# A change to a kernel

A Trainium2 kernel in raw Bass. Each change is traced through the code before it is run; then its result is given, and at the end why.

## The inputs

From the reference program:

~~~python
D_MODEL = 2048
BATCH = 1
SEQ = 256
DEPTH = 1
CTX_LEN = 256
GRID_W = 64
MIX_W = 2 * D_MODEL
SSD_W = MIX_W // 2
SSD_HEADS = 32
SSD_HEAD_DIM = SSD_W // SSD_HEADS
SSD_GROUPS = 8
SSD_STATE = 128
SSD_CHUNK = 128
CONV_W = 5
MLP_W = MIX_W - SSD_W
MLP_GROUPS = 16
MLP_GROUP_DIM = MLP_W // MLP_GROUPS
MLP_CHUNK = 128
GN = SSD_GROUPS * SSD_STATE
XBC_W = SSD_W + 2 * GN
DT_W = 2 * SSD_HEADS
IN_W = XBC_W + DT_W + SSD_W + 3 * MLP_W
EPS = 1e-6
DEPTH_2 = 2
N_EVEN = (DEPTH_2 + 1) // 2
N_ODD = DEPTH_2 // 2
A_HEAD_DIM = 64
A_HEADS = D_MODEL // 128
A_KV_HEADS = A_HEADS // 8
A_WIDTH = A_HEADS * A_HEAD_DIM
A_KV_WIDTH = A_KV_HEADS * A_HEAD_DIM
WINDOW = 128
A_BLOCK = 128
ROPE_THETA = 10000.0
B_HEAD_DIM = 128
B_HEADS = (D_MODEL // 2) // B_HEAD_DIM
B_WIDTH = B_HEADS * B_HEAD_DIM
B_CHUNK = 16
LB_FLOOR = 1e-30
C_HEAD_DIM = 128
C_HEADS = D_MODEL // C_HEAD_DIM
C_WIDTH = C_HEADS * C_HEAD_DIM
C_BLOCK = 128
EVEN_IN = sum(EVEN_SPLITS)
EVEN_MIX = A_WIDTH + B_WIDTH
def setup_inputs(seed=0):
    out = dict(first_inputs(seed))
    for name, value in second_inputs(seed + 1).items():
        if name != "x":
            out[name + "_2"] = value
    return out
def setup_inputs(seed=0):
    import zlib
    import numpy as np
    out = dict(_drawn_inputs(seed))
    spreads = {}
    factors = {'ctx': 4.622,
     'c_ctx': 4.426,
     'b_ada': 4.169,
     'g_post': 3.173,
     'conv_b': 8.0,
     'd_skip': 5.058,
     'g_ssd': 4.526,
     'g_v': 8.0,
     'b_s': 5.33,
     'g_mlp': 4.696,
     'ln_even_2': 4.652,
     'q_norm_a_2': 8.0,
     'k_norm_a_2': 8.0,
     'sinks_a_2': 7.825,
     'g_norm_b_2': 7.903,
     'ln_odd_2': 5.619}
    for name, (base, spread) in spreads.items():
        noise = np.random.default_rng([zlib.crc32(name.encode()), seed]).standard_normal(out[name].shape)
        drawn = base * np.exp(spread * noise) if base else spread * noise
        out[name] = __import__('jax').numpy.asarray(drawn.astype(out[name].dtype))
    for name, factor in factors.items():
        out[name] = (out[name] * factor).astype(out[name].dtype)
    return out
~~~

## The kernel

This version passes the check below. Parts that the changes do not touch are left out, as marked.

~~~python
import numpy as np
import concourse.bass as bass
from concourse import mybir
from contextlib import ExitStack
F32 = mybir.dt.float32
F32R = mybir.dt.float32r
ALU = mybir.AluOpType
ACT = mybir.ActivationFunctionType
AX = mybir.AxisListType
P = 128
D = 2048
KT = D // P
SEQ = 256
NT = SEQ // P
EPS = 1e-6
NCOL = 512
UPC = 8
GPC = 4
GRID_W, ROWS = 64, 4
SSD_W, HEADS, HD, GROUPS, STATE = 2048, 32, 64, 8, 128
# ... lines 21 to 97 left out
for _m in range(16):
    _at = len([x for x in PREFIX[:PREFIX.index(("w", 0, _m))] if x[0] in ("ada", "w")])
    LOADS.insert(_at - (4 if _m < 14 else 0), ("w", 0, _m))
VEC_AT = 14
def ada_slot(n):
# ... lines 103 to 108 stand in the diff
def pair_of(ph, j):
    return (j + PAIR0.get(ph, 0)) % 2
def banks_of(ph, mode, j):
    if mode == "wide":
        return [0, 1, 2, 3]
    if mode == "half":
        return [0, 1]
    if mode == "pair":
# ... lines 117 to 139 left out
def two_blocks_kernel(nc, ins, out):
    chunk0, c = {}, 0
    before, told = {}, {}
    uses, tells = [0] * 4, [0] * 4
    for name, n, mode, _ in PHASES:
        chunk0[name] = c
# ... lines 146 to 172 left out
    HHI = at("h_hi", 48, [P, 2, KT, SEQ], F32R)
    HLO = at("h_lo", 80, [P, 2, KT, SEQ], F32R)
# ... lines 175 to 181 left out
    STAT = at("stat", kb, [P, 64]); kb += 0.25
# ... lines 183 to 200 left out
    XH = at("x_h", 128, [P, NT, SSD_W])
# ... lines 202 to 206 left out
    XC = at("x_ctx", 185, [P, NT, 512])
# ... lines 208 to 211 left out
    V = at("v", 64, [P, NT, D])
# ... lines 213 to 216 left out
    Y = at("y", 64, [P, NT, D])
# ... lines 218 to 227 left out
    X1 = at("x1", 144, [P, NT, D])
    O = at("o", 64, [P, NT, D])
    XR = at("x_again", 96, [P, NT, D])
# ... lines 231 to 276 left out
    SB = [nc.alloc_psum_tensor(f"side{b}", [P, 512], F32) for b in range(4)]
    ctx = ExitStack()
    with ctx:
        def sem(name):
            return ctx.enter_context(nc.semaphore(name))
        con_in, vec_in, x_in, bc_in = sem("con_in"), sem("vec_in"), sem("x_in"), sem("bc_in")
# ... lines 283 to 286 left out
        hi_ready, lo_ready, unit_used = sem("hi_ready"), sem("lo_ready"), sem("unit_used")
# ... lines 288 to 294 left out
        z_ok, conv_ok, silu_ok, t_done, t_free = sem("z_ok"), sem("conv_ok"), sem("silu_ok"), sem("t_done"), sem("t_free")
# ... lines 296 to 302 left out
        t_ok, gate_ok, gate_free, tsq_ok, tstd_ok, tn_ok, h_turned, h_hi, h_lo = (sem(n) for n in (
            "t_ok", "gate_ok", "gate_free", "tsq_ok", "tstd_ok", "tn_ok", "h_turned", "h_hi", "h_lo"))
        yg_ok, ysq_ok, ystd_ok, yn_ok = (sem(n) for n in (
            "yg_ok", "ysq_ok", "ystd_ok", "yn_ok"))
        gg_done, gg_ok, osq_ok, o_ok, ostd_ok, x_ok = (sem(n) for n in (
# ... lines 308 to 320 left out
        y2_lo, aw_ok = sem("y2_lo"), sem("aw_ok")
        qk_ok, cv_ok, n3_ok, z_done, ab_ok, spm_ok, sum_done, w3_ok, oc_done, oc_ok = (sem(n) for n in (
            "qk_ok", "cv_ok", "n3_ok", "z_done", "ab_ok", "spm_ok", "sum_done", "w3_ok", "oc_done", "oc_ok"))
        stored = sem("stored")
        rows_in = [sem(f"rows_in{x}") for x in range(2)]
        def full(eng, ph, j, b, i=0, step=1):
            if b == banks_of(ph, mode_of[ph], j)[-1]:
                last = 2 * UPC - 1 if ph == "B0" else (chunk0[ph] + j + 1) * UPC
                eng.wait_ge(unit_used, last if isinstance(i, int) and i == 0 else i * (step * UPC) + last)
            else:
                eng.wait_ge(acc_done[b], told[ph, j][b] + 1 + i)
        block = ctx.enter_context(nc.Block())
        class Seq:
            def __init__(self, eng, s):
                self.eng, self.s, self.n, self.loop = eng, s, 0, None
            def __call__(self, ins):
# ... lines 337 to 339 left out
                self.eng.wait_ge(self.s, at_)
# ... lines 341 to 354 left out
        def vec_load(eng, tiles, t0, names, signal):
            for t, rows in enumerate(tiles, t0):
                for n, k in rows:
# ... lines 358 to 361 left out
                        src = src[0:128] if n == "conv_w0" else src[128:160]
                    else:
                        a = dram[n]
                        while len(a.shape) > 1 and a.shape[0] == 1:
                            a = a[0]
# ... lines 367 to 376 stand in the diff
                if not last:
                    one(c + 1, u, nn)
                if UPC + u in mid:
                    mid[UPC + u]()
            evict()
        @block.sync
        def _(sp):
            sp.dma_start(CON[:, 0:P], dram["const_a"][:, 0:P]).then_inc(con_in, 16)
            sp.dma_start(XIN[:, 0], dram["x"][0].rearrange("(t p) d -> p t d", p=P)).then_inc(x_in, 16)
            sp.dma_start(XIN[:, 1], dram["ctx"][0].rearrange("(t p) d -> p t d", p=P)).then_inc(ctx_in, 16)
            for kind, e, u in LOADS:
                if kind == "ada":
                    n = AW4 * e + u
                    if n == 9:
                        sp.wait_ge(turned, KT)
                    elif 6 <= n < 9:
                        sp.wait_ge(ada_used, n - 2)
                    elif n >= 12:
                        sp.wait_ge(ada_used, n - 5)
# ... lines 396 to 399 left out
                else:
                    k = u // 2 * 2
                    if u >= 4:
                        sp.wait_ge(lo_ready, u - 3)
                    if u % 2:
                        for o, col, n in ((0, SSD_W + NCOL, 256), (256, XBC_W, 64)):
                            sp.dma_start(RAW[:, u % 4, :, o:o + n], w_of["w_in"][:, k:k + 2, col:col + n]).then_inc(raw_in[u % 4], 16)
                    else:
                        sp.dma_start(RAW[:, u % 4], w_of["w_in"][:, k:k + 2, SSD_W:SSD_W + NCOL]).then_inc(raw_in[u % 4], 16)
            def load(ph, c, j, src, col, n, kt0=0, side=None):
                if not isinstance(c, int):
                    col = sp.snap(col)
                for u in range(UPC):
                    sp.wait_ge(lo_ready, c * UPC + u - 3)
# ... lines 414 to 432 left out
            sp.wait_ge(bg_ok, 4)
            sp.dma_start(WS[:], dram["w_s"][0].rearrange("g q k -> q g k")).then_inc(ws_in, 16)
            sp.wait_ge(st_done, 8)
            sp.dma_start(GV[:], dram["g_v"][0].partition_broadcast(P)).then_inc(gv_in, 16)
# ... lines 437 to 441 left out
            cO = chunk0["O1"]
            load("O1", cO, 0, "w_out", 0, NCOL, kt0=KT)
            def gate_load(b):
                for n in range(32):
                    if GATE_BEAT[n] == b:
                        if n >= 3:
                            sp.wait_ge(gate_used, n - 2)
# ... lines 449 to 451 left out
            sp.wait_ge(h_turned, 8)
            for j in range(1, 8):
                if j == 2:
                    sp.dma_start(XR[:], dram["x"][0].rearrange("(t p) d -> p t d", p=P)).then_inc(x_in, 16)
# ... lines 456 to 458 left out
            for name, at_, n in (("q_norm_a_2", 0, 64), ("k_norm_a_2", 64, 64), ("sinks_a_2", 128, 16)):
                sp.dma_start(NB[:, at_:at_ + n], dram[name][0].partition_broadcast(P)).then_inc(nb_in, 16)
            sp.dma_start(GNC[:], dram["g_norm_b_2"].rearrange("o p -> p o")).then_inc(nb_in, 16)
            sp.wait_ge(x_ok, 8)
            sp.dma_start(HM[:], dram["const_b"].rearrange("p (l q) -> p l q", l=8)).then_inc(hm_in, 16)
# ... lines 464 to 470 left out
            for j in range(4):
                load("O2", j + chunk0["O2"], 0, "w_out_even_2", j * NCOL, NCOL, kt0=8)
            C3 = chunk0["CQ0"]
            for q in range(4):
                for x in range(3):
# ... lines 476 to 491 stand in the diff
                done = []
                if mode in ("wide", "half", "pair"):
                    bank = SB[1:3] if mode == "pair" else ACC
                    for b in range(4 if mode == "wide" else 2):
                        for kk in range(2):
                            kt = 2 * u + kk
                            w = (WHI[:, s, kk, b * P:(b + 1) * P], WLO[:, s, kk, b * P:(b + 1) * P])
                            h = (HHI[:, :, kt, :], HLO[:, :, kt, :])
# ... lines 500 to 503 left out
                    if mode == "pair":
# ... lines 505 to 510 left out
                        done = [(0, o)]
                elif mode == "feat":
                    for b4 in range(4):
                        b = 2 * pair + b4 // 2
                        for kk in range(2):
                            kt = 2 * u + kk
                            w = (WHI[:, s, kk, b4 * P:(b4 + 1) * P], WLO[:, s, kk, b4 * P:(b4 + 1) * P])
                            h = (HHI[:, 0, kt, :], HLO[:, 0, kt, :])
                            for m, (l, r) in enumerate(passes(w, h)):
                                o = nc.tensor.matmul(ACC[b][:, (b4 % 2) * SEQ:(b4 % 2 + 1) * SEQ], l, r,
                                                     start=first and kk == 0 and m == 0 and b4 % 2 == 0,
                                                     stop=last and kk == 1 and m == 2, skip_group_check=True)
# ... lines 523 to 529 stand in the diff
                            h = tuple(H[:, kt, t * P:(t + 1) * P] for H in left(kt0))
                            w = (WHI[:, s, kk, 0:n], WLO[:, s, kk, 0:n])
                            for m, (l, r) in enumerate(passes(h, w)):
                                o = nc.tensor.matmul(ACC[b][:, 0:n], l, r, start=first and kk == 0 and m == 0,
# ... lines 534 to 548 stand in the diff
                            if n or not isinstance(i, int):
                                pe.wait_ge(acc_free[b], i + n)
                    lastu = last and u == UPC - 1
                    if u in ahead:
                        ahead[u]()
                    done = unit(ph, c, u, pair, first and u == 0, lastu, kt0, mode, turn)
# ... lines 555 to 560 stand in the diff
                pe.wait_ge(vec_in, 16 * 12)
                pe.wait_ge(vec_ok, 1)
                for t, r in enumerate(VEC_ROWS):
                    o = nc.tensor.transpose(SB[0][:, t * P:t * P + r], VR[0:r, t, :], con("ident", r)[:, 0:r])
                o.then_inc(vec_turned, 1)
            pe.wait_ge(sc_ok, 3)
# ... lines 567 to 580 left out
            def turn(kt):
# ... lines 582 to 589 left out
            for pos, (kind, r, u) in enumerate(PREFIX):
# ... lines 591 to 596 left out
                else:
                    if u == 0:
                        pe.wait_ge(xt_act, KT // 2)
                        pe.wait_ge(xt_dve, KT // 2)
# ... lines 601 to 603 left out
                    done = unit("BD" if u % 2 else "B0", 0, u // 2, 0, u < 2, u >= 14, m=u)
                    done[-1][1].then_inc(unit_used, 1)
                if pos == VEC_AT:
                    turn_vec()
            def turn_ctx_b(k, cb):
                n = 4 * k + cb
                pe.wait_ge(silu_ok, n + 1)
                if n >= 4:
                    pe.wait_ge(t_free, n - 3)
# ... lines 613 to 618 left out
                o.then_inc(t_done, 1)
            def turn_x(n, cb):
                pe.wait_ge(silu_ok, n + 1)
                pe.wait_ge(t_free, n - 3)
# ... lines 623 to 625 left out
                o.then_inc(t_done, 1)
# ... lines 627 to 729 left out
            cV, cU, cM, cS, cO = (chunk0[n] for n in ("V", "U", "M", "S", "O1"))
# ... lines 731 to 743 left out
            def gate_sum(q):
                pe.wait_ge(gate_used, q * 8 + 8)
                if q == 0:
                    pe.wait_ge(h_lo, 32)
                for k in range(4):
                    o = nc.tensor.matmul(SB[q][:, k:k + 1], GAC[:, k * P:(k + 1) * P], con("one")[:, 0:1],
                                         start=True, stop=True)
# ... lines 751 to 757 left out
            def turn_half(src, ok, n_ok, x, k0, prior):
                b = x % 4
                pe.wait_ge(ok, n_ok)
                if x >= 4:
                    pe.wait_ge(h_lo, 16 * k0 + 2 * (x - 3))
                else:
                    pe.wait_ge(prior[0], prior[1])
                for k in range(2):
                    for t in range(NT):
                        kt = 2 * x + k
                        o = nc.tensor.transpose(SB[b][:, k * SEQ + t * P:k * SEQ + (t + 1) * P], src[:, t, kt * P:(kt + 1) * P], con("ident"))
                o.then_inc(h_turned, 1)
            def gate_beats(j):
                def beat(b):
                    for q in range(4):
                        if b == GSUM_BEAT[q]:
                            gate_sum(q)
                        if b == GSUM_BEAT[q] + 3:
                            gate_rows(q)
                return {u: (lambda u=u: beat(8 * j + u)) for u in range(UPC)}
            chunk("S", cS + 2, 2, hooks={7: lambda: turn_half(T, tn_ok, 2, 0, 0, (y_ok, 8))})
            hk = {u: (lambda u=u: turn_half(T, tn_ok, 2, u + 1, 0, (y_ok, 8))) for u in range(7)}
# ... lines 780 to 797 stand in the diff
                        turn_head(L, x)
                    pe.wait_ge(h_lo, 16 * (L + 2) + 2 * u + 2)
                chunk(ph, c, 0, ahead={u: (lambda u=u: ahead(u)) for u in range(UPC)})
            def rstd_rows(L):
                pe.wait_ge(rstd_ok, L + 1)
                pe.wait_ge(h_lo, 16 * (L + 3))
# ... lines 804 to 807 left out
            def att_level(hb, l):
                n = hb * 9 + l
                if l == 0:
                    pe.wait_ge(ki_ok, hb + 1)
                    pe.wait_ge(bq_ok, hb + 1)
                    pe.wait_ge(h_lo, 48)
# ... lines 814 to 917 left out
            C2 = chunk0["BF0"]
# ... lines 919 to 925 left out
            chunk("O2", C2 + cc, 0, kt0=1, turn=8, hooks=beats2(cc),
                  ahead={u: (lambda u=u: pe.wait_ge(y2_lo, 2 * u + 2)) for u in range(UPC)})
            for j in range(1, 4):
                chunk("O2", C2 + cc + j, j, kt0=1, turn=8,
                      hooks={u + 1: (lambda u=u: turn_head(1, u)) for u in range(6)} if j == 3 else {})
            def stick_scores(h):
                pe.wait_ge(qk_ok, 4 * (h // 4) + 4)
                pe.wait_ge(h_lo, 64)
# ... lines 934 to 979 left out
            C3 = chunk0["CQ0"]
            beats3 = lambda cc: {u: (lambda u=u: side3(8 * cc + u)) for u in range(UPC)}
            head_chunk(1, "CQ0", C3, {3: (6, 7)})
            chunk("CK0", C3 + 1, 0, hooks={1: lambda: rstd_rows(1)})
            chunk("CV0", C3 + 2, 0)
            for j in range(9):
                chunk("CR", C3 + 3 + j, j, mode="tok" if j % 3 == 2 else "feat", hooks=beats3(3 + j))
            for j in range(4):
                chunk("CG", C3 + 12 + j, j, hooks=beats3(12 + j))
# ... lines 989 to 995 stand in the diff
            def hi(c, u, n):
                act.wait_ge(raw_in[u % 4], (c * 2 + (u // 4 + 1)) * 16 + (u % 2) * 64)
                if not (isinstance(c, int) and c * UPC + u < 4):
                    act.wait_ge(unit_used, c * UPC + (u - 3))
                act.copy(WHI[:, u % 4, :, 0:n], RAW[:, u % 4, :, 0:n]).then_inc(hi_ready, 1)
# ... lines 1001 to 1004 left out
            act.copy(SC[:, :, 0:2], VT[:, 0, 0:32].rearrange("p (s k) -> p k s", s=2)).then_inc(sc_ok, 1)
            def vec_out():
# ... lines 1007 to 1011 left out
                act.copy(VT[:, 3, 0:rest[3]], SB[0][:, 3 * P:3 * P + rest[3]]).then_inc(vec_ok, 1)
                act.copy(IDR[:], con("ident"))
            def xt_out(kt):
                act.wait_ge(turned, kt + 1)
                act.copy(XT[:, :, kt, :], ACC[kt % 4][:].rearrange("p (a t) -> p a t", a=2)).then_inc(xt_act, 1)
            def squares_in(t):
                act.wait_ge(ctx_in if t >= 2 else x_in, 16)
                if t:
                    act.wait_ge(nsq_ok, t)
                act.activation(JUNK[:], XIN[:, t // 2, t % 2, :], ACT.Square, accum_out=STAT[:, t:t + 1]).then_inc(nsq_ok, 1)
            def root_in():
                act.wait_ge(nrt_ok, 1)
                act.activation(STAT[:, 8:12], STAT[:, 4:8], ACT.Sqrt).then_inc(nrt_ok, 1)
            def norm_last():
                act.wait_ge(rec_ok, 1)
                act.activation(XIN[:, 1, 1, :], XIN[:, 1, 1, :], ACT.Copy, scale=STAT[:, 15:16]).then_inc(xn_ok, 1)
# ... lines 1028 to 1037 left out
            def z_out(z, bank):
                act.copy(grid(z)[:, :, 2:2 + GRID_W], rows(bank))
                act.copy(z[:, ZX + 2:ZX + 2 + SEQ], bank[:, SEQ:]).then_inc(z_ok, 1)
            def evict_pair():
                act.wait_ge(unit_used, 2 * UPC)
                for b in range(2):
                    z_out(ZB2[:, b, :], SB[1 + b])
                act.copy(DTC[:], SB[0][0:64, :]).then_inc(dtc_ok, 1)
            def evict_wide(n, c, i=0, ph="B0", j=0):
                for b in banks_of(ph, mode_of[ph], j):
# ... lines 1048 to 1050 left out
                    if not (isinstance(n, int) and n < 12):
                        act.wait_ge(t_done, n + b - 3)
# ... lines 1053 to 1055 left out
            def evict_feat(n, ph, j):
                for b4 in range(4):
# ... lines 1058 to 1060 left out
                    if n == 24:
                        act.wait_ge(t_done, n + b4 - 3)
                    act.copy(grid(ZB[:, b4])[:, :, 2:2 + GRID_W], rows(ACC[b][:, (b4 % 2) * SEQ:(b4 % 2 + 1) * SEQ])).then_inc(z_ok, 1)
# ... lines 1064 to 1071 left out
            def silu_x(n, cb):
                act.wait_ge(conv_ok, n + 1)
                act.activation(rows(ZB[:, cb, ZX + 2:ZX + 2 + SEQ]), grid(CV[:, cb])[:, :, 0:GRID_W], ACT.Silu)
                act.activation(CV[:, cb, ZX:], CV[:, cb, ZX:], ACT.Silu).then_inc(silu_ok, 1)
# ... lines 1076 to 1087 left out
            def cum_out():
                act.wait_ge(cums_done, 1)
                s = SB[2][:, 0:128].rearrange("p (t h) -> p t h", t=NT)
                act.copy(ACS[:, 0], s).then_inc(cums_ok, 1)
# ... lines 1092 to 1098 left out
                act.dma_start(acs_dram.rearrange("d h q -> (d h) q"), ART[:]).then_inc(stored, 16)
            def states_out(k):
                act.wait_ge(st_done, k * 2 + 1)
                for d in range(2):
                    act.wait_ge(st_done, k * 2 + d + 1)
                    act.copy(ST[:, d, bass.ds(k * 512, 512)], SB[d][:]).then_inc(st_free, 1)
            H = lambda f, *a: (lambda: f(*a))
            def first_hi(m):
                act.wait_ge(raw_in[m % 4], (m // 4 + 1) * (32 if m % 2 else 16))
                if m >= 4:
                    act.wait_ge(unit_used, m - 3)
                n = 320 if m % 2 else NCOL
                act.copy(WHI[:, m % 4, :, 0:n], RAW[:, m % 4, :, 0:n]).then_inc(hi_ready, 1)
# ... lines 1112 to 1132 left out
            X0, C0 = chunk0["X"], chunk0["C"]
            mid = {4 + cb: H(silu_b, 1, cb) for cb in range(4)}
            mid[3] = lambda: (dt_exp(), silu_b(0, 3))
            split_steps(act, hi, "X", X0, 0, mid, H(evict_wide, 8, X0, 0, "X", 0))
            split_steps(act, hi, "X", X0 + 1, 1, {3: cum_out, **{4 + cb: H(silu_x, 8 + cb, cb) for cb in range(4)}},
                        H(evict_wide, 12, X0 + 1, 0, "X", 1))
            with act.Fori(0, 2) as i:
# ... lines 1140 to 1146 stand in the diff
            mid[3] = H(states_out, 3)
            split_steps(act, hi, "C", C0 + 1, 1, mid, H(evict_feat, 28, "C", 1))
            def acc_wait(ph, j, b, i=0):
                full(act, ph, j, b, i, 2)
            def v_out(j):
                for t in range(NT):
# ... lines 1153 to 1155 left out
                    act.activation(ACC[b][:], ACC[b][:], ACT.Square,
                                   accum_out=STAT[:, 16 + 4 * t + j:17 + 4 * t + j]).then_inc(v_ok, 1)
                    act.wait_ge(v_ok, 2 * j + t + 1)
                    act.sem_inc(acc_free[b], 1)
            def v_std():
                act.wait_ge(vstd_ok, 1)
                act.activation(STAT[:, 26:28], STAT[:, 24:26], ACT.Sqrt).then_inc(vstd_ok, 1)
# ... lines 1163 to 1169 left out
            def cb_out(g):
                act.wait_ge(cb_done, g + 1)
                act.copy(CBS[:], SB[2][:].rearrange("p (k q) -> p k q", k=NT)).then_inc(cbs_ok, 1)
            def rows_load(g, x):
                if isinstance(g, int) and g == 0:
                    act.wait_ge(stored, 16)
# ... lines 1176 to 1207 left out
            cV, cU, cM, cS, cO = (chunk0[n] for n in ("V", "U", "M", "S", "O1"))
# ... lines 1209 to 1223 left out
            def squares(src, ok, n_ok, col, done_, n_prev=0):
                act.wait_ge(ok, n_ok)
                for t in range(NT):
                    for q in range(4):
                        if n_prev + 4 * t + q:
                            act.wait_ge(done_, n_prev + 4 * t + q)
                        act.activation(DUMP[:], src[:, t, q * NCOL:(q + 1) * NCOL], ACT.Square,
                                       accum_out=STAT[:, col + 4 * t + q:col + 4 * t + q + 1]).then_inc(done_, 1)
            def root(s, c):
                act.wait_ge(s, 1)
                act.activation(STAT[:, c + 2:c + 4], STAT[:, c:c + 2], ACT.Sqrt).then_inc(s, 1)
            def sqrt_table():
                act.activation(STAT[:, 62:63], STAT[:, 42:43], ACT.Sqrt)
            def gate_row_out(b):
                act.wait_ge(gg_done, b + 1)
                act.copy(GG[:, b * NCOL:(b + 1) * NCOL], SB[b][:]).then_inc(gg_ok, 1)
            def half_hi(dst, gname, x, k0):
                act.wait_ge(h_turned, 8 * k0 + x + 1)
                for k in range(2):
                    kt = 2 * x + k
                    act.activation(dst[:, kt, :], SB[x % 4][:, k * SEQ:(k + 1) * SEQ], ACT.Copy,
                                   scale=vec(gname, kt)).then_inc(h_hi, 1)
            def y_squares(j):
                act.wait_ge(yg_ok, 2 * j + 2)
                for t in range(NT):
                    if j or t:
                        act.wait_ge(ysq_ok, 2 * j + t)
                    act.activation(DUMP[:], Y[:, t, j * NCOL:(j + 1) * NCOL], ACT.Square,
                                   accum_out=STAT[:, 44 + 4 * t + j:45 + 4 * t + j]).then_inc(ysq_ok, 1)
# ... lines 1253 to 1257 left out
            mid[9] = H(half_hi, GHI, "g_mlp", 6, 0)
            mid[10] = lambda: (half_hi(GHI, "g_mlp", 7, 0), y_squares(1), y_squares(2))
            split_steps(act, hi, "S", cS + 3, 3, mid, H(gate_out, "S", 3, 0, 14))
            sqrt_table()
            hi(cO, 3, NCOL)
            y_squares(3)
            hi(cO, 4, NCOL)
# ... lines 1265 to 1279 stand in the diff
                    if r or t:
                        act.wait_ge(osq_ok, 2 * r + t)
                    act.activation(DUMP[:], ACC[b][:], ACT.Square,
                                   accum_out=STAT[:, 16 + 4 * t + r:17 + 4 * t + r]).then_inc(osq_ok, 1)
            def gate_beats(j):
                return {s: H(gate_row_out, q) for q in range(4)
                        for s in range(3, 11) if 8 * j + s == GSUM_BEAT[q] + 8}
            for r in range(4):
                if r:
# ... lines 1289 to 1307 stand in the diff
                first_half(x)
            hi(C2, 4, NCOL)
            first_half(4)
            first_half(5)
            hi(C2, 5, NCOL)
            first_half(6)
            first_half(7)
# ... lines 1315 to 1340 left out
            def att_wide(hb):
                n = hb * 9 + 8
                act.wait_ge(at_done, n + 1)
                act.copy(AT8[:, hb], SB[2 * (n % 2)][:].rearrange("p (h q) -> p h q", h=4)).then_inc(aw_ok, 1)
# ... lines 1345 to 1363 left out
            def head_roots():
                act.wait_ge(arms_ok, 1)
                act.activation(ST2[:, 1], ST2[:, 0], ACT.Sqrt).then_inc(arms_ok, 1)
            def qt_out(n):
                act.wait_ge(aq_turned, n + 1)
                dst = KTT[:] if n == 0 else QT[:, 2 * n - 2:2 * n, :]
                act.copy(dst, SB[n % 4][0:64, :].rearrange("p (h t) -> p h t", h=2)).then_inc(qt_ok, 1)
# ... lines 1371 to 1454 left out
            C3 = chunk0["CQ0"]
# ... lines 1456 to 1520 left out
            for j in range(4):
                split_steps(act, hi, "O3", C3 + 16 + j, j, {u: (lambda u=u: side3(8 * (16 + j) + u)) for u in range(3, 11)},
                            nothing, last=j == 3)
        @block.vector
        def _(dve):
            seq = Seq(dve, dve_seq)
            def lo(c, u, n):
                dve.wait_ge(hi_ready, c * UPC + (u + 1))
                dve.tensor_tensor(WLO[:, u % 4, :, 0:n], RAW[:, u % 4, :, 0:n],
                                  WHI[:, u % 4, :, 0:n].bitcast(F32), ALU.subtract).then_inc(lo_ready, 1)
# ... lines 1531 to 1574 left out
            def gate_col_out(q):
                dve.wait_ge(gsum_done, q + 1)
                s_ = slice(4 * q, 4 * q + 4)
                seq(dve.tensor_tensor(MOD[:, 5, s_], SB[q][:, 0:4], vec("b_ada", 32 + 4 * q, 4), ALU.add))
                dve.tensor_tensor(MOD[:, 4, s_], MOD[:, 5, s_], vec("g_post", 4 * q, 4), ALU.mult).then_inc(mod_ok, 1)
            def gate_mult(q):
                dve.wait_ge(gg_ok, q + 1)
                s_ = slice(q * NCOL, (q + 1) * NCOL)
                for t in range(NT):
                    seq(dve.tensor_tensor(O[:, t, s_], O[:, t, s_], GG[:, s_], ALU.mult))
            def gate_beats(j, more={}):
                def beat(s):
                    if s in more:
                        more[s]()
                    for n in range(32):
                        if GATE_BEAT[n] == 8 * j + s:
                            gate_mac(n)
                    for q in range(4):
                        if GSUM_BEAT[q] + 4 == 8 * j + s:
                            gate_col_out(q)
                        if q < 3 and GSUM_BEAT[q] + 9 == 8 * j + s:
                            gate_mult(q)
                return {s: (lambda s=s: beat(s)) for s in range(3, 11)}
# ... lines 1598 to 1650 left out
            def conv(n, blk, cb, ctx=True):
# ... lines 1652 to 1654 left out
                else:
                    dve.wait_ge(t_done, n - 3) if not (isinstance(n, int) and n >= 24) else None
# ... lines 1657 to 1662 left out
                dve.scalar_tensor_tensor(v[:, 0:end], z[:, 4:4 + end], w(4), v[:, 0:end], ALU.mult, ALU.add).then_inc(conv_ok, 1)
            def b_out(n, cb):
                dve.wait_ge(t_done, n + 1)
                dve.tensor_copy(BK[:, :, n * P:(n + 1) * P], SB[cb][:, 0:256].rearrange("p (t n) -> p t n", t=NT)).then_inc(t_free, 1)
            def x_out(k, cb):
                n = k * 4 + (8 + cb)
                dve.wait_ge(t_done, n + 1)
                s = SB[cb][:].rearrange("p (t n) -> p t n", t=4)
                dve.tensor_copy(XH[:, :, bass.ds(k * 512 + cb * P, P)], s[:, 0:2])
                dve.tensor_copy(XC[:, :, cb * P:(cb + 1) * P], s[:, 2:4]).then_inc(t_free, 1)
            def weigh(k, first=False):
                dve.wait_ge(t_free, k * 4 + 12)
# ... lines 1675 to 1683 left out
            def dt_bias():
                dve.wait_ge(dt_turned, 1)
                dve.wait_ge(bc_in, 64)
                dve.tensor_tensor(AW[:, 0], SB[3][:, 0:256].rearrange("p (t h) -> p t h", t=4),
                                  BCS[:, 0:64].unsqueeze(1).to_broadcast([P, 4, 64]), ALU.add).then_inc(dtr_ok, 1)
# ... lines 1689 to 1712 left out
            split_steps(dve, lo, "X", X0, 0, mid, lambda: None)
            def conv_mid(n, k):
                mid = {3 + cb: H(conv, n + cb, k * 4 + cb, cb) for cb in range(4)}
                for cb in range(4):
                    f = H(x_out, k, cb)
                    mid[5 + cb] = both(mid[5 + cb], f) if 5 + cb in mid else f
                return mid
            mid = conv_mid(8, 0)
            mid[4] = both(cum_in, mid[4])
            mid[9] = H(weigh, 0, True)
            split_steps(dve, lo, "X", X0 + 1, 1, mid, lambda: None)
            with dve.Fori(0, 2) as i:
                seq.enter(i, 16)
                mid = conv_mid(i * 4 + 12, i + 1)
# ... lines 1727 to 1733 stand in the diff
            split_steps(dve, lo, "C", C0 + 1, 1, {3 + cb: H(conv, 24 + cb, 24 + cb, cb, False) for cb in range(4)}, nothing)
            def ws_out(x):
                dve.wait_ge(ws_turned, x + 1)
                dve.wait_ge(silu_ok, 32)
                dve.tensor_copy(WST[:, 4 * x:4 * x + 4, :], SB[x][:].rearrange("p (g q) -> p g q", g=4)).then_inc(ws_ok, 1)
            def mean_root(ready, n, col, c, s):
                dve.wait_ge(ready, n)
                seq(dve.tensor_reduce(STAT[:, c:c + 2], STAT[:, col:col + 8].rearrange("p (t q) -> p t q", t=NT), AX.X, ALU.add))
                dve.tensor_scalar(STAT[:, c:c + 2], STAT[:, c:c + 2], 1.0 / D, EPS, ALU.mult, ALU.add).then_inc(s, 1)
            def invert(s, c):
                dve.wait_ge(s, 2)
                seq(dve.reciprocal(STAT[:, c + 2:c + 4], STAT[:, c + 2:c + 4]))
# ... lines 1746 to 1784 left out
            def y_sum(g):
                dve.wait_ge(y_done, g * 4 + 4)
                y = Y[:, :, bass.ds(g * 256, 256)]
                dve.tensor_tensor(y, SB[2][:].rearrange("p (t e) -> p t e", t=NT), y, ALU.add).then_inc(y_ok, 1)
# ... lines 1789 to 1801 left out
            cV, cU, cM, cS, cO = (chunk0[n] for n in ("V", "U", "M", "S", "O1"))
# ... lines 1803 to 1820 left out
            def t_norm():
                mean_root(tsq_ok, 8, 32, 40, tstd_ok)
                invert(tstd_ok, 40)
                for t in range(NT):
                    dve.tensor_scalar(T[:, t], T[:, t], STAT[:, 42 + t:43 + t], None, ALU.mult).then_inc(tn_ok, 1)
            def half_lo(dst, hi_t, gname, x, k0):
                for k in range(2):
                    kt = 2 * x + k
                    dve.wait_ge(h_hi, 16 * k0 + 2 * x + 2)
                    dve.scalar_tensor_tensor(dst[:, kt, :], SB[x % 4][:, k * SEQ:(k + 1) * SEQ], vec(gname, kt),
                                             hi_t[:, kt, :].bitcast(F32), ALU.mult, ALU.subtract).then_inc(h_lo, 1)
            split_steps(dve, lo, "S", cS + 2, 2, {5: t_norm}, H(gated, Y, "S", 2, 12, yg_ok))
            mid = {u: H(half_lo, GLO, GHI, "g_mlp", u - 3, 0) for u in range(3, 11)}
            split_steps(dve, lo, "S", cS + 3, 3, mid, H(gated, Y, "S", 3, 14, yg_ok))
            lo(cO, 3, NCOL)
            lo(cO, 4, NCOL)
            mean_root(ysq_ok, 8, 44, 52, ystd_ok)
            lo(cO, 5, NCOL)
            invert(ystd_ok, 52)
# ... lines 1840 to 1849 stand in the diff
            def lower_bound():
                dve.wait_ge(lb_sem, 2)
                seq(dve.reciprocal(LBC[:, 0], LBC[:, 5]))
                seq(dve.tensor_tensor(LBC[:, 1], LBC[:, 0], LBC[:, 5], ALU.mult))
                seq(dve.tensor_tensor(LBC[:, 0], LBC[:, 1], LBC[:, 1], ALU.subtract))
                seq(dve.tensor_scalar(LBC[:, 1], LBC[:, 0], -1.0, 1.0, ALU.mult, ALU.add))
# ... lines 1856 to 1863 stand in the diff
                    s = slice(r * NCOL, (r + 1) * NCOL)
                    if r < 3:
                        dve.tensor_copy(O[:, t, s], ACC[b][:]).then_inc(o_ok, 1)
                    else:
                        dve.wait_ge(gg_ok, 4)
                        dve.tensor_tensor(O[:, t, s], ACC[b][:], GG[:, s], ALU.mult).then_inc(o_ok, 1)
                    dve.wait_ge(o_ok, 2 * r + t + 1)
                    dve.sem_inc(acc_free[b], 1)
            for r in range(4):
# ... lines 1873 to 1887 stand in the diff
                dve.tensor_scalar(ST3[:, 8:10], ST3[:, 14:16], 1.0 / D, EPS, ALU.mult, ALU.add).then_inc(nrt_ok, 1)
                dve.wait_ge(nrt_ok, 2 * L + 4)
                dve.reciprocal(ST3[:, 12:14], ST3[:, 10:12]).then_inc(rstd_ok, 1)
            def rstd_rows(L):
                dve.wait_ge(rb_done, L + 1)
                seq(dve.tensor_copy(RB[:], SB[3][:, 0:SEQ]))
# ... lines 1894 to 1909 stand in the diff
            first_half(6)
            first_half(7)
            lo(C2, 6, NCOL)
            lo(C2, 7, NCOL)
            def feat_scale(ph, dst, n):
# ... lines 1915 to 1971 left out
            def head_means():
                dve.wait_ge(asq_ok, 2)
                seq(dve.tensor_reduce(ST2[:, 1], SQ[:].rearrange("p t (h e) -> p t h e", e=A_D), AX.X, ALU.add))
                dve.tensor_scalar(ST2[:, 0], ST2[:, 1], 1.0 / A_D, EPS, ALU.mult, ALU.add).then_inc(arms_ok, 1)
# ... lines 1976 to 2124 left out
            C3 = chunk0["CQ0"]
# ... lines 2126 to 2167 left out
                dve.tensor_tensor(flat(GLO), SB[2 + SIDE3_USER["turn", x] % 2][:], flat(GHI).bitcast(F32),
                                  ALU.subtract).then_inc(y2_lo, 1)
# ... lines 2170 to 2203 left out
        def _(pool):
# ... lines 2205 to 2248 left out
            pool.tensor_scalar(NEG3[:, 1], con("one"), -1.0, None, ALU.mult)
# ... lines 2250 to 2267 left out
~~~

## The check

Each version is built for the chip and then run in the instruction-level simulator with its race detector on. The run must end, and the outputs must be finite and agree with the reference within bounds. A version can fail by a data race, a semaphore race, a deadlock, NaN or inf, wrong values, a read of memory that it has not written, or a refusal by the build. The simulator fills memory that was never written with NaN and refuses most reads of bytes that still belong to an earlier tile.

## Change 1, to the kernel above

~~~diff
--- before.py
+++ after.py
@@ -103,6 +103,8 @@
     return n if n < 6 else 3 + n % 3 if n % 6 < 3 else n % 3
 def ada_uses(n):
     return len([m for m in range(n + 1) if ada_slot(m) == ada_slot(n)])
+X1_ORDER = [(0, 0), (0, 1), (1, 0), (1, 1), (0, 2), (1, 2), (0, 3), (1, 3)]
+X1_DONE = [1 + max(n for n, (_, p) in enumerate(X1_ORDER) if p == q) for q in range(4)]
 GATE_BEAT = [11 + 3 * n // 2 for n in range(32)]
 GSUM_BEAT = [GATE_BEAT[8 * q + 7] for q in range(4)]
 PAIR0 = {"BQ0": 1, "BQ1": 1, "AQ": 1, "BI": 1, "BG": 1, "AG": 1, "O2": 1, "CQ0": 1, "CV0": 1, "CG": 1, "O3": 1}
@@ -367,10 +369,11 @@
                         src = a if len(a.shape) == 2 else a.rearrange("(r p) -> r p", p=P)
                     r0 = VEC[n][1]
                     eng.dma_start(VR[r0:r0 + k, t, :], src).then_inc(signal, 16)
-        def split_steps(eng, one, ph, c, j, mid, evict, last=False, before_evict=3):
+        def split_steps(eng, one, ph, c, j, mid, evict, last=False, before_evict=3, start=3):
             n, nn = ncol_of[ph], next_ncol(ph, j)
             for u in range(3, UPC):
-                one(c, u, n)
+                if u >= start:
+                    one(c, u, n)
                 if u in mid:
                     mid[u]()
             for u in range(before_evict):
@@ -476,16 +479,19 @@
                     load("CR", C3 + 3 * q + x, 0, "w_in_odd_2", x * D + q * NCOL, NCOL)
             run("CG", "w_in_odd_2", 3 * D)
             run("O3", "w_out_odd_2", 0)
-            for j in range(4):
+            out_t = out[0].rearrange("(t p) d -> p t d", p=P)
+            for j in range(3):
                 sp.wait_ge(x_ok, 2 * j + 18)
-                sp.dma_start(out[0].rearrange("(t p) d -> p t d", p=P)[:, :, j * NCOL:(j + 1) * NCOL],
-                             X1[:, :, j * NCOL:(j + 1) * NCOL]).then_inc(stored, 16)
-            sp.wait_ge(stored, 80)
+                sp.dma_start(out_t[:, :, j * NCOL:(j + 1) * NCOL], X1[:, :, j * NCOL:(j + 1) * NCOL]).then_inc(stored, 16)
+            for t in range(NT):
+                sp.wait_ge(x_ok, 23 + t)
+                sp.dma_start(out_t[:, t, 3 * NCOL:], X1[:, t, 3 * NCOL:]).then_inc(stored, 16)
+            sp.wait_ge(stored, 96)
         @block.tensor
         def _(pe):
             def passes(l, r):
                 return ((l[0], r[0]), (l[0], r[1]), (l[1], r[0]))
-            def unit(ph, c, u, pair, first, last, kt0=0, mode=None, turn=0, m=None):
+            def unit(ph, c, u, pair, first, last, kt0=0, mode=None, turn=0, m=None, ts=range(NT)):
                 mode, n = mode_of[ph] if mode is None else mode, ncol_of.get(ph, NCOL)
                 pe.wait_ge(lo_ready, (c * UPC + u if m is None else m) + 1)
                 s = (u if m is None else m) % 4
@@ -523,7 +529,7 @@
                         if b4 % 2:
                             done.append((b, o))
                 else:
-                    for t in range(NT):
+                    for t in ts:
                         b = 2 * pair + t
                         for kk in range(2):
                             kt = (2 * u + kk + turn) % KT
@@ -534,15 +540,15 @@
                                                      stop=last and kk == 1 and m == 2)
                         done.append((b, o))
                 if last:
-                    for b, o in done[:-1]:
+                    for b, o in done if len(ts) == 1 and ts[0] == 0 else done[:-1]:
                         o.then_inc(acc_done[b], 1)
                 return done
             def left(kt0):
                 return {0: (HHI[:, 0], HLO[:, 0]), KT: (GHI, GLO), 1: (HHI[:, 1], HLO[:, 1])}[kt0]
-            def chunk(ph, c, j, i=0, hooks={}, kt0=0, first=True, last=True, pair=None, mode=None, turn=0, ahead={}):
+            def chunk(ph, c, j, i=0, hooks={}, kt0=0, first=True, last=True, pair=None, mode=None, turn=0, ahead={}, split=False):
                 mode = mode_of[ph] if mode is None else mode
                 pair = pair_of(ph, j) if pair is None else pair
-                for u in range(UPC):
+                for u in range(4 if split else UPC):
                     if u == 0 and first:
                         for b in banks_of(ph, mode_of[ph], j + 1 if mode == "tok2" else j):
                             n = before[ph, j][b]
@@ -555,6 +561,14 @@
                     done[-1][1].then_inc(unit_used, 1)
                     if u in hooks:
                         hooks[u]()
+                if split:
+                    for t in range(NT):
+                        for u in range(4, UPC):
+                            done = unit(ph, c, u, pair, False, u == UPC - 1, kt0, mode, turn, ts=(t,))
+                            if t:
+                                done[-1][1].then_inc(unit_used, 1)
+                            if t == 0 and u in hooks:
+                                hooks[u]()
             pe.wait_ge(con_in, 48)
             nc.tensor.transpose(SB[0][:, 0:32], VR[0:32, 0, :], con("ident", 32)[:, 0:32]).then_inc(vec_turned, 1)
             def turn_vec():
@@ -780,18 +794,20 @@
             chunk("S", cS + 3, 3, hooks=hk)
             pe.wait_ge(h_lo, 16)
             chunk("O1", cO, 0, kt0=KT, last=False, pair=0)
-            for x in range(8):
-                turn_half(Y, yn_ok, 2, x, 1, (h_lo, 16))
-            pe.wait_ge(h_lo, 32)
-            chunk("O1", cO + 1, 1, first=False, pair=0)
+            def y_ahead(u):
+                if u < 4:
+                    turn_half(Y, yn_ok, 2, 2 * u, 1, (h_lo, 16))
+                    turn_half(Y, yn_ok, 2, 2 * u + 1, 1, (h_lo, 16))
+                pe.wait_ge(h_lo, 16 + 2 * u + 2)
+            chunk("O1", cO + 1, 1, first=False, pair=0, ahead={u: (lambda u=u: y_ahead(u)) for u in range(UPC)})
             chunk("O1", cO + 2, 2, kt0=KT, last=False, pair=1, hooks=gate_beats(2))
             chunk("O1", cO + 3, 3, first=False, pair=1, hooks=gate_beats(3))
             chunk("O1", cO + 4, 4, kt0=KT, last=False, pair=0, hooks=gate_beats(4))
             chunk("O1", cO + 5, 5, first=False, pair=0, hooks=gate_beats(5))
             chunk("O1", cO + 6, 6, kt0=KT, last=False, pair=1, hooks=gate_beats(6))
-            chunk("O1", cO + 7, 7, first=False, pair=1, hooks=gate_beats(7))
+            chunk("O1", cO + 7, 7, first=False, pair=1, hooks=gate_beats(7), split=True)
             def turn_head(L, x):
-                turn_half(X1, x_ok, 8 * L + 2 * (x // 2) + 2, x, L + 2, ((gg_ok, 4), (y2_lo, 16))[L])
+                turn_half(X1, x_ok, 8 + 2 * (x // 2) + 2 if L else X1_DONE[x // 2], x, L + 2, ((gg_ok, 4), (y2_lo, 16))[L])
             def head_chunk(L, ph, c, turns):
                 def ahead(u):
                     for x in turns.get(u, ()):
@@ -989,7 +1005,7 @@
             chunk("O3", C3 + 16, 0, kt0=KT, hooks=beats3(16),
                   ahead={u: (lambda u=u: pe.wait_ge(y2_lo, 16 + u + 1)) for u in range(UPC)})
             for j in range(1, 4):
-                chunk("O3", C3 + 16 + j, j, kt0=KT)
+                chunk("O3", C3 + 16 + j, j, kt0=KT, split=j == 3)
         @block.scalar
         def _(act):
             seq = Seq(act, act_seq)
@@ -1140,7 +1156,13 @@
                 mid = {4 + cb: H(silu_x, i * 4 + 12 + cb, cb) for cb in range(4)}
                 mid[3] = H(states_out, i)
                 split_steps(act, hi, "X", i + (X0 + 2), 0, mid, H(evict_wide, i * 4 + 16, 0, i, "X", 2))
-            mid = {4 + cb: H(silu_x, 20 + cb, cb) for cb in range(4)}
+            def x_last(cb):
+                act.wait_ge(t_done, 20 + cb + 1)
+                s = SB[cb][:].rearrange("p (t n) -> p t n", t=4)
+                act.copy(XH[:, :, 1536 + cb * P:1536 + (cb + 1) * P], s[:, 0:2])
+                act.copy(XC[:, :, cb * P:(cb + 1) * P], s[:, 2:4]).then_inc(t_free, 1)
+            mid = {4: H(silu_x, 20, 0), 5: lambda: (silu_x(21, 1), x_last(0)), 6: lambda: (silu_x(22, 2), x_last(1)),
+                   7: lambda: (silu_x(23, 3), x_last(2)), 8: lambda: x_last(3)}
             mid[3] = H(states_out, 2)
             split_steps(act, hi, "C", C0, 0, mid, H(evict_feat, 24, "C", 0))
             mid = {4 + cb: H(silu_c, 0, cb) for cb in range(4)}
@@ -1265,15 +1287,18 @@
             root(ystd_ok, 52)
             for u in range(5, 8):
                 hi(cO, u, NCOL)
-            for x in range(8):
-                half_hi(HHI[:, 0], "g_ssd", x, 1)
             for u in range(3):
                 hi(cO + 1, u, NCOL)
+            for x in range(0, 8, 2):
+                half_hi(HHI[:, 0], "g_ssd", x, 1)
+                half_hi(HHI[:, 0], "g_ssd", x + 1, 1)
+                if x < 6:
+                    hi(cO + 1, 3 + x // 2, NCOL)
             def lower_bound_exp():
                 act.wait_ge(lb_sem, 1)
                 act.activation(LBC[:, 5], LBC[:, 5], ACT.Exp).then_inc(lb_sem, 1)
-            def o_out(r):
-                for t in range(NT):
+            def o_out(r, ts=range(NT)):
+                for t in ts:
                     b = 2 * (r % 2) + t
                     j = 2 * r + 1
                     acc_wait("O1", j, b)
@@ -1289,19 +1314,28 @@
                     mid = {4: lower_bound_exp} if r == 1 else gate_beats(2 * r)
                     split_steps(act, hi, "O1", cO + 2 * r, 2 * r, mid, nothing)
                 split_steps(act, hi, "O1", cO + 2 * r + 1, 2 * r + 1, gate_beats(2 * r + 1),
-                            H(o_out, r) if r < 3 else lambda: (sqrt_table(), o_out(3)))
-            root(ostd_ok, 56)
+                            H(o_out, r) if r < 3 else lambda: (gate_row_out(3), sqrt_table(), o_out(3, (0,))),
+                            before_evict=3 if r < 3 else 0, start=6 if r == 0 else 3)
+            def o_root(t):
+                act.wait_ge(ostd_ok, 2 * t + 1)
+                act.activation(STAT[:, 58 + t:59 + t], STAT[:, 56 + t:57 + t], ACT.Sqrt).then_inc(ostd_ok, 1)
+            C2 = chunk0["BF0"]
+            hi(C2, 0, NCOL)
+            o_root(0)
+            hi(C2, 1, NCOL)
+            hi(C2, 2, NCOL)
+            o_out(3, (1,))
+            o_root(1)
             def in_squares(L, q):
                 for t in range(NT):
+                    act.wait_ge(x_ok, 8 + 2 * q + t + 1 if L else X1_DONE[q])
                     n = 8 * L + 2 * q + t
-                    act.wait_ge(x_ok, n + 1)
                     act.wait_ge(nsq_ok, n + 4)
                     act.activation(D3[:], X1[:, t, q * NCOL:(q + 1) * NCOL], ACT.Square,
                                    accum_out=ST3[:, 4 * t + q:4 * t + q + 1]).then_inc(nsq_ok, 1)
             def in_root(L):
                 act.wait_ge(nrt_ok, 2 * L + 3)
                 act.activation(ST3[:, 10:12], ST3[:, 8:10], ACT.Sqrt).then_inc(nrt_ok, 1)
-            C2 = chunk0["BF0"]
             first_half = lambda x: half_hi(HHI[:, 0], "ln_even_2", x, 2)
             hi(C2, 3, NCOL)
             for x in range(4):
@@ -1727,7 +1761,7 @@
                 mid[9] = H(weigh, i + 1)
                 split_steps(dve, lo, "X", i + (X0 + 2), 0, mid, lambda: None)
                 seq.leave(2)
-            mid = conv_mid(20, 3)
+            mid = {3 + cb: H(conv, 20 + cb, 12 + cb, cb) for cb in range(4)}
             mid[9] = H(weigh, 3)
             split_steps(dve, lo, "C", C0, 0, mid, lambda: None)
             nothing = lambda: None
@@ -1840,10 +1874,13 @@
             for t in range(NT):
                 dve.tensor_scalar(Y[:, t], Y[:, t], STAT[:, 54 + t:55 + t], None, ALU.mult).then_inc(yn_ok, 1)
                 lo(cO, 6 + t, NCOL)
-            for x in range(8):
-                half_lo(HLO[:, 0], HHI[:, 0], "g_ssd", x, 1)
             for u in range(3):
                 lo(cO + 1, u, NCOL)
+            for x in range(0, 8, 2):
+                half_lo(HLO[:, 0], HHI[:, 0], "g_ssd", x, 1)
+                half_lo(HLO[:, 0], HHI[:, 0], "g_ssd", x + 1, 1)
+                if x < 6:
+                    lo(cO + 1, 3 + x // 2, NCOL)
             def lower_bound_start():
                 lb = vec("lower_bounds_2", 0, 8)
                 dve.tensor_tensor(LBC[:, 5], lb, lb, ALU.subtract).then_inc(lb_sem, 1)
@@ -1856,8 +1893,8 @@
                 seq(dve.tensor_scalar(LBC[:, 5], LBC[:, 0], LB_FLOOR, None, ALU.max))
                 dve.tensor_tensor(LBC[:, 2], LBC[:, 5], LBC[:, 0], ALU.subtract).then_inc(lb_sem, 1)
                 dve.wait_ge(lb_sem, 3)
-            def o_part(r):
-                for t in range(NT):
+            def o_part(r, ts=range(NT)):
+                for t in ts:
                     b = 2 * (r % 2) + t
                     full(dve, "O1", 2 * r + 1, b)
                     dve.wait_ge(osq_ok, 2 * r + t + 1)
@@ -1873,15 +1910,22 @@
                 if r:
                     more = {3: lower_bound_start, 5: lower_bound} if r == 1 else {}
                     split_steps(dve, lo, "O1", cO + 2 * r, 2 * r, gate_beats(2 * r, more), nothing)
-                split_steps(dve, lo, "O1", cO + 2 * r + 1, 2 * r + 1, gate_beats(2 * r + 1), H(o_part, r))
-            mean_root(osq_ok, 8, 16, 56, ostd_ok)
-            invert(ostd_ok, 56)
-            dve.wait_ge(x_in, 32)
-            def x_part(q):
+                split_steps(dve, lo, "O1", cO + 2 * r + 1, 2 * r + 1, gate_beats(2 * r + 1),
+                            H(o_part, r) if r < 3 else H(o_part, 3, (0,)), before_evict=3 if r < 3 else 0,
+                            start=6 if r == 0 else 3)
+            def o_mean(t):
+                dve.wait_ge(osq_ok, 7 + t)
+                seq(dve.tensor_reduce(STAT[:, 56 + t:57 + t], STAT[:, 16 + 4 * t:20 + 4 * t], AX.X, ALU.add))
+                dve.tensor_scalar(STAT[:, 56 + t:57 + t], STAT[:, 56 + t:57 + t], 1.0 / D, EPS, ALU.mult,
+                                  ALU.add).then_inc(ostd_ok, 1)
+            def o_invert(t):
+                dve.wait_ge(ostd_ok, 2 * t + 2)
+                seq(dve.reciprocal(STAT[:, 58 + t:59 + t], STAT[:, 58 + t:59 + t]))
+            def x_part(n):
+                t, q = X1_ORDER[n]
                 s_ = slice(q * NCOL, (q + 1) * NCOL)
-                for t in range(NT):
-                    dve.scalar_tensor_tensor(X1[:, t, s_], O[:, t, s_], STAT[:, 58 + t:59 + t], XR[:, t, s_],
-                                             ALU.mult, ALU.add).then_inc(x_ok, 1)
+                dve.scalar_tensor_tensor(X1[:, t, s_], O[:, t, s_], STAT[:, 58 + t:59 + t], XR[:, t, s_],
+                                         ALU.mult, ALU.add).then_inc(x_ok, 1)
             def rstd(L):
                 dve.wait_ge(nsq_ok, 8 * L + 12)
                 seq(dve.tensor_reduce(ST3[:, 14:16], ST3[:, 0:8].rearrange("p (t q) -> p t q", t=NT), AX.X, ALU.add))
@@ -1894,16 +1938,29 @@
             twice = RB[:].unsqueeze(1).to_broadcast([P, 2, SEQ])
             C2 = chunk0["BF0"]
             first_half = lambda x: half_lo(HLO[:, 0], HHI[:, 0], "ln_even_2", x, 2)
+            o_mean(0)
+            lo(C2, 0, NCOL)
+            o_invert(0)
+            dve.wait_ge(x_in, 32)
             x_part(0)
             x_part(1)
+            lo(C2, 1, NCOL)
+            o_mean(1)
+            o_part(3, (1,))
+            o_invert(1)
+            x_part(2)
+            x_part(3)
+            first_half(0)
+            lo(C2, 2, NCOL)
+            first_half(1)
+            x_part(4)
+            x_part(5)
             lo(C2, 3, NCOL)
-            first_half(0)
-            first_half(1)
-            x_part(2)
             first_half(2)
             first_half(3)
+            x_part(6)
+            x_part(7)
             lo(C2, 4, NCOL)
-            x_part(3)
             first_half(4)
             first_half(5)
             lo(C2, 5, NCOL)
~~~

### Trace

1. Hunks in order.
 - `X1_ORDER`/`X1_DONE` tables.
 - `split_steps` gets `start`.
 - SP stores column block 3 of `out` per token tile, with `stored` waits going 80 → 96.
 - `unit` gets `ts`, and `acc_done` is signalled for `ts=(0,)`.
 - `chunk` gets `split`.
 - PE interleaves the Y transposes into `O1` chunk 1 and splits `O1` chunk 7 and `O3` chunk 3. `turn_head` uses `X1_DONE`.
 - ACT takes over the last `x_out` as `x_last` (banks `SB[0..3]`, `XH`, `XC`, `t_free`).
 - ACT and DVE reorder hi/lo and half_hi/half_lo in `O1` chunk 1.
 - The end of `O1` becomes per-t: `o_out`, `o_part`, `o_mean`, `o_root`, `o_invert`, `x_part(n)`.

2. Tables. Block q=0 sits at n=0,2 → 3; q=1 at 1,3 → 4; q=2 at 4,5 → 6; q=3 at 6,7 → 8. `X1_DONE=[3,4,6,8]`. `turn_half` for x reads columns 256x to 256x+255, so q=x//2 covers it in both tiles. `in_squares(0,q)` waits the same values. For L=1, `8 + 2*q + t + 1` equals the old n+1.

3. Does the split keep counts? Units 0..3 run both tiles. Then t=0 runs 4..7 and t=1 runs 4..7. `unit_used` rises only in the t=1 pass, 8 per chunk in total. At t=0, u=7, `len(ts) == 1 and ts[0] == 0` gives one `acc_done` increment on the even bank. At t=1, `done[:-1]` is empty. These are the counts of a normal chunk. `start` is False and stop falls at u=7 for each bank, so each bank stays one accumulation group.

4. Can the t=0 pass starve? It needs units 4..7 resident before any of them is released. `hi(c,7)` waits `unit_used >= c*8+4`, met by units 0..3. The slots are 0..3, one each, and none is overwritten until `hi(C2,0)` waits `C2*8-3`, meaning unit 4 is finished for t=1 too. That is the slot it overwrites.

5. Hooks in chunk 7. `GSUM_BEAT=[21,33,45,57]`. `gate_sum(3)` falls at u=1, and `gate_rows(3)` at beat 60, u=4, in the t=0 pass. It depends on DVE `gate_col_out(3)` at beat 61, step 5. Step 5 needs `hi(c,5)`, so `unit_used` c*8+2, already given. With `before_evict=0`, steps 8..10 vanish. The ACT entry lost is beat 65, step 9, `gate_row_out(3)`, and it is called explicitly before `o_out(3,(0,))`. DVE entries at 64..66: no `GATE_BEAT` (maximum 57), and `gate_mult` for q=2 is at 54, in j=6. Nothing is dropped.

6. End of `O1`. ACT squares bank 2, and `osq_ok` becomes 7. DVE `o_part(3,(0,))` waits 7 and `gg_ok` 4. `o_mean(0)` waits 7 and reduces STAT 16..19, the columns `16 + 4*t + r` of t=0. `ostd_ok` is 1, `o_root(0)` makes 2, and `o_invert(0)` waits 2. Then ACT runs hi(C2,1), hi(C2,2) and `o_out(3,(1,))` on bank 3 via `unit_used`, so `osq_ok` is 8. `o_mean(1)` reads 20..23 and gives 3, `o_root(1)` 4, `o_invert(1)` waits 4. The two engines alternate, so no foreign increment can meet a wait. ACT and DVE touch bank 2 while PE writes bank 3: different banks.

7. Do `x_part(0)`, `x_part(1)` write too early? They write X1 tile 0, 144..152 KiB, while PE may still read `HHI[:,0]` (48..64) and `HLO[:,0]` (80..96). O is 64..80 and XR 96..112, all disjoint. XR is covered by `dve.wait_ge(x_in, 32)`. O block 3 of tile 1 is written by `o_part(3,(1,))` before `x_part(7)`. GG is read by that `o_part` after the first two X1 writes; GG's address is left out, so this point stays open on the printed lines.

8. Circular wait at BF0? DVE reaches `first_half(0)` with `x_ok`=4; PE transposes 0..3 need 3,3,4,4. Transpose 4 needs 6 and `h_lo` 34; DVE gives both with `first_half(0)`, `first_half(1)`, `x_part(4)`, `x_part(5)`. `lo(C2,2)` needs `hi(C2,2)`, issued by ACT before `o_out(3,(1,))`. `lo(C2,3)` needs `hi(C2,3)`, whose `unit_used` wait is for chunk 7. `x_part(6)` and `x_part(7)` now come before `lo(C2,4)`, earlier than before. The `turns` map of layer 0 is left out, but every supply it could need now comes no later relative to `lo(C2,4)`.

9. `O1` chunk 1. `y_ahead(0)`: transposes 0,1, then `h_lo>=18`; unit 0 reads kt 0,1, produced by half 0. `y_ahead(1)`: 2,3, then 20. `y_ahead(2)`: 4 (waits 18), 5 (20), then 22. `y_ahead(3)`: 6 (22), 7 (24), then 24. u=7 waits 32. ACT: `hi(cO+1,0..2)`, halves 0,1, hi 3 (chunk 0 all used), halves 2,3 (transposed after unit 0, which needs only `h_lo` 18 and lo 0), hi 4 (unit 0 used), halves 4,5 (after unit 1, `h_lo` 20), hi 5 (unit 1 used), halves 6,7 (after unit 2, `h_lo` 22). DVE mirrors it, each lo behind its hi. No cycle. `start=6` then resumes at unit 6 on both engines, units 3..5 having been done once.

10. A side effect: `lo_ready` now advances before all of Y is transposed, so SP runs ahead, to the first gate loads. Newly exposed bytes are Y (64..80), `HHI[:,0]` and `HLO[:,0]`. XR is 96..112, outside them. Gate buffers are live beside O at 64..80 and the same H halves, so they cannot lie there. O itself is first written after chunk 1's last matmul into bank 0.

11. `x_last`. `t_free` now has two incrementers. Can ACT's 21st land before DVE's 20th and satisfy PE's `t_free >= 18`? `x_last(0)` follows `silu_x(20,0)`, which waits `conv_ok >= 21`. `conv(20)` follows `x_out` 19 on the DVE, a strict FIFO per the Trainium skill's TensorE page, and waits `t_done` 17. ACT's increment is therefore behind all 20. The same chain puts `weigh(2)`, which is earlier in DVE order, before the `XC` overwrite. `weigh(3)` waits 3*4+12=24, which is ACT's last.

12. Lost waits. The removed `x_out` held DVE at `t_done` 24 before `conv(24)` rewrites CV, and that conv has no `t_done` wait for n>=24. `weigh(3)` at step 9 waits `t_free` 24, given only after `t_done` 24, so the order survives. Reuse of `SB[0..3]`: states for k=3 need the weighed data, thus 24 as well. ACT blocks at the same step numbers where DVE did, after that step's hi. Column 1536+cb*128 equals 3*512+cb*128. ACT reading PSUM and writing SBUF is legal.

13. Final store. `x_ok` targets are 18, 20, 22, then 23 and 24. `stored` is 16 from `acs_dram` + 48 + 32 = 96. The `O3` evacuation on DVE is left out; two increments per block are implied by the old `2 * j + 18`, with the t order unseen.

14. Weighing: every printed chain closes. The riskiest new access is the ACT copy out of `SB[cb]` under shared `t_free`, closed by `silu_x`'s `conv_ok` wait and `weigh`'s wait for 24. Open remainders are GG's address against X1 and the order of the last two `x_ok` increments; neither shows a fault. The forecast is a pass.

Verdict before the run: it passes the check (chance of passing: 84 in 100).

### Result

The version passed the check. It also gave the right result on a Trainium2 chip.

## Why change 1 passed

A near version deadlocked:

~~~text
DeadlockException: Deadlock detected!
simulate(): machine quiescent with 10 timeline(s) still parked — deadlock:
  The program has branches, so an instruction said to be still to come may never run.
  Core 0: DVE is stuck at I-18457 (TensorTensor, kernel.py:1906): gg_ok (Sem197) is 3 and must be >= 4. Everything found on this core that adds to it has run; ACT I-14508 (TensorCopy, kernel.py:1261) is the last in program order.
  Core 0: SP is stuck at I-922 (DMACopy, kernel.py:418): lo_ready (Sem125) is 264 and must be >= 265. DVE I-18465 (TensorTensor, kernel.py:1563) would add 1, but comes 4 instructions after I-18457, where DVE is stuck; 295 more instructions would add to it.
[cut]
~~~

From that version to this one:

~~~diff
--- before.py
+++ after.py
@@ -1315,5 +1315,5 @@
                     split_steps(act, hi, "O1", cO + 2 * r, 2 * r, mid, nothing)
                 split_steps(act, hi, "O1", cO + 2 * r + 1, 2 * r + 1, gate_beats(2 * r + 1),
-                            H(o_out, r) if r < 3 else lambda: (sqrt_table(), o_out(3, (0,))),
+                            H(o_out, r) if r < 3 else lambda: (gate_row_out(3), sqrt_table(), o_out(3, (0,))),
                             before_evict=3 if r < 3 else 0, start=6 if r == 0 else 3)
             def o_root(t):
~~~

The easiest break is `gate_row_out(3)`, the fourth ACT call that raises `gg_ok`. `GATE_BEAT[31]` is 11 + 46 = 57, so `GSUM_BEAT[3] + 8` is 65 = 8*7 + 9: step 9 of the last `O1` chunk. In `split_steps`, steps 8 to 10 exist only in `for u in range(before_evict)`. The change passes `before_evict=0` there, so the dictionary entry at step 9 is never called. The older kernel was protected by the default of 3, which ran it before the eviction.

The explicit call in `lambda: (gate_row_out(3), sqrt_table(), o_out(3, (0,)))` restores it. The near version lacks only that call. Its message says DVE is stuck with `gg_ok` at 3 and needing 4, and that everything found that adds to it has run. That is `dve.wait_ge(gg_ok, 4)` in the `r == 3` branch of `o_part`. SP stands behind it: its `lo_ready` needs 265, and the adding instruction follows the stuck one on DVE.

The call can complete where it stands: `gate_sum(3)` is hooked at unit 1 and `gate_rows(3)` at unit 4, in the first split pass. The rule comes from the code and the message: a wait needs executed increments that add up to the value it names.

The trace in hindsight. The forecast was right. Step 5 decided it: it placed the lost ACT entry at beat 65, step 9, and found the explicit call. Step 7 left the address of GG open against X1. Step 10 inferred from liveness where the gate buffers lie, and steps 8 and 13 used the left-out `turns` map and `O3` evacuation order. The passing run shows no race or wrong value from these in the simulator, and the chip result was right too. The trace named no second fault.

To carry over. When a change shortens or skips steps of a shared stepping helper, list every callback keyed to the dropped step numbers on each engine, and check that each semaphore those callbacks raise still reaches the value its last wait names.
